# A change to a kernel

A Trainium2 kernel in raw Bass. Each change is traced through the code before it is run; then its result is given, and at the end why.

## The inputs

From the reference program:

~~~python
D_MODEL = 1024
BATCH = 1
SEQ = 256
DEPTH = 1
DEC_BATCH = 8
DEC_SEQ = 1
PAST_LEN = 2048
PAGE_SIZE = 128
POOL_WIDTH = 1024
POOL_WINDOWS = (2, 4, 8, 16)
POOL_GROUPS = len(POOL_WINDOWS)
POOL_GROUP_WIDTH = POOL_WIDTH // POOL_GROUPS
POOL_BUF = max(POOL_WINDOWS) - 1
RET_HEADS = 4
RET_QK_DIM = D_MODEL // RET_HEADS
RET_V_DIM = 2 * D_MODEL // RET_HEADS
RET_QK_WIDTH = RET_HEADS * RET_QK_DIM
RET_V_WIDTH = RET_HEADS * RET_V_DIM
RET_CHUNK = 128
ROPE_BASE = 10000.0
IN_SIZES = (POOL_WIDTH, RET_QK_WIDTH, RET_QK_WIDTH, RET_V_WIDTH, RET_V_WIDTH, D_MODEL, D_MODEL)
IN_WIDTH = sum(IN_SIZES)
IN_SPLITS = tuple(int(s) for s in np.cumsum(IN_SIZES)[:-1])
N_EXPERTS = 32
TOP_K = 4
D_EXPERT = D_MODEL
SWIGLU_LIMIT = 7.0
SWIGLU_ALPHA = 1.702
N_MOD = 6
EPS = 1e-6
kernel_name = "pool_retention_moe_adaln_decode_step"
_drawn_inputs = setup_inputs
def setup_inputs(seed: int = 0) -> dict:
    key = jax.random.key(seed)
    ks = jax.random.split(key, 24)
    f32 = jnp.float32
    D, E, F = D_MODEL, N_EXPERTS, D_EXPERT
    def nrm(k, shape, scale):
        return jax.random.normal(k, shape, f32) * scale
    return {
        "x_prompt": nrm(ks[0], (BATCH, SEQ, D), 1.0),
        "x_sample": nrm(ks[1], (DEC_BATCH, DEC_SEQ, D), 1.0),
        "c_prompt": nrm(ks[2], (BATCH, D), 1.0),
        "c_sample": nrm(ks[3], (DEC_BATCH, D), 1.0),
        "state_pool": nrm(ks[4], (DEPTH, DEC_BATCH, POOL_BUF, POOL_WIDTH), 1.0),
        "state_ret": nrm(ks[5], (DEPTH, DEC_BATCH, RET_HEADS, RET_QK_DIM, RET_V_DIM), 1.0),
        "w_ada": nrm(ks[6], (DEPTH, D, N_MOD * D), 0.5 * D ** -0.5),
        "b_ada": nrm(ks[7], (DEPTH, N_MOD * D), 0.02),
        "norm1_g": 1.0 + nrm(ks[8], (DEPTH, D), 0.1),
        "w_in": nrm(ks[9], (DEPTH, D, IN_WIDTH), D ** -0.5),
        "w_pool": nrm(ks[10], (DEPTH, POOL_GROUPS, POOL_GROUP_WIDTH, POOL_GROUP_WIDTH), POOL_GROUP_WIDTH ** -0.5),
        "pool_scale": 1.0 + nrm(ks[11], (DEPTH, POOL_WIDTH), 0.1),
        "w_up_pool": nrm(ks[12], (DEPTH, POOL_WIDTH, D), POOL_WIDTH ** -0.5),
        "w_up_ret": nrm(ks[13], (DEPTH, RET_V_WIDTH, D), RET_V_WIDTH ** -0.5),
        "w_out": nrm(ks[14], (DEPTH, D, D), D ** -0.5),
        "norm2_g": 1.0 + nrm(ks[15], (DEPTH, D), 0.1),
        "w_router": nrm(ks[16], (DEPTH, D, E), D ** -0.5),
        "b_router": nrm(ks[17], (DEPTH, E), 0.01),
        "w_expert_in": nrm(ks[18], (DEPTH, E, D, 2 * F), D ** -0.5),
        "b_expert_in": nrm(ks[19], (DEPTH, E, 2 * F), 0.01),
        "w_expert_out": nrm(ks[20], (DEPTH, E, F, D), F ** -0.5),
        "b_expert_out": nrm(ks[21], (DEPTH, E, D), 0.01),
        "final_norm_g": 1.0 + nrm(ks[22], (D,), 0.1),
    }
def setup_inputs(seed=0):
    import zlib
    import numpy as np
    out = dict(_drawn_inputs(seed))
    spreads = {}
    factors = {'pool_scale': 2.763, 'b_router': 7.716, 'b_expert_in': 29.991, 'b_expert_out': 36.611}
    for name, (base, spread) in spreads.items():
        noise = np.random.default_rng([zlib.crc32(name.encode()), seed]).standard_normal(out[name].shape)
        drawn = base * np.exp(spread * noise) if base else spread * noise
        out[name] = __import__('jax').numpy.asarray(drawn.astype(out[name].dtype))
    for name, factor in factors.items():
        out[name] = (out[name] * factor).astype(out[name].dtype)
    return out
~~~

## The kernel

This version passes the check below. Parts that the changes do not touch are left out, as marked.

~~~python
from contextlib import ExitStack
import numpy as np
import concourse.bass as bass
from concourse import mybir
F32 = mybir.dt.float32
F32R = mybir.dt.float32r
BF16 = mybir.dt.bfloat16
U32 = mybir.dt.uint32
I32 = mybir.dt.int32
ALU = mybir.AluOpType
ACT = mybir.ActivationFunctionType
AX = mybir.AxisListType.X
P = 128
D = 1024
KC = D // P
TP, TS = 256, 8
T = TP + TS
# ... lines 18 to 25 left out
E = 32
TOPK = 4
# ... lines 28 to 50 left out
ITEMS = E + T * TOPK // SLOTS
# ... lines 52 to 100 left out
def trunk_kernel(nc, x_prompt, x_sample, c_prompt, c_sample, state_pool, state_ret, w_ada, b_ada, norm1_g, w_in,
# ... lines 102 to 107 left out
    with ctx:
        top = [(nc.sbuf_base + 63) // 64 * 64]
        def at(name, shape, offset, dt=F32):
            return nc.alloc_sbuf_tensor_at(name, shape, dt, offset=offset)
        def size(shape, dt=F32):
            return (int(np.prod(shape[1:])) * (2 if dt == BF16 else 4) + 31) // 32 * 32
        def new(name, shape, dt=F32):
            t = at(name, shape, top[0], dt)
            top[0] += size(shape, dt)
            return t
        dead_at = top[0] + 4 * CONST["ones"][0]
        ct = new("ct", [P, CONST_W])
        xT = new("xT", [P, KC, T])
# ... lines 121 to 125 left out
        sq_at = top[0]
        sq = new("sq", [P, 2, T])
        u_tail = new("u_tail", [P, KC, BUF + TS])
        outer_sum = new("outer_sum", [P, KC, TS])
        dead_end = top[0]
        ring_at = top[0]
        ring = [new(f"ring{s}", [P, KC, COL]) for s in range(RING)]
        work = top[0]
        projT = new("projT", [P, NCH, T])
        h_at = top[0]
        hT = new("hT", [P, KC, T])
        v_at = top[0]
        vtok = new("vtok", [P, 3, HEADS * VD])
        misc = top[0]
        top[0] += 2 * 4096
        c_at = top[0]
        scoresT = new("scoresT", [P, 2, TP + P])
        s_stage_at = top[0]
        s_stage = new("s_stage", [P, 2, VD])
        q_mask = new("q_mask", [P, 2 * HEADS, TS, TS])
        assert top[0] <= nc.sbuf_usable_end, (top[0], nc.sbuf_usable_end)
        xtok = at("xtok", [P, 3, D], v_at)
        rows72 = at("rows72", [72, P], v_at + 12288)
        crow = at("crow", [NB, D], v_at + 12800)
        csil = at("csil", [NB, D], v_at + 16896)
        cT = at("cT", [P, KC, GROUP], c_at)
        gate_at = work + G0 * T * 4
        ext = at("ext", [P, KC, EXT], gate_at)
        sum2 = at("sum2", [P, KC, EXT], gate_at + size([P, KC, EXT]))
        sum4 = at("sum4", [P, 6, EXT], gate_at + 2 * size([P, KC, EXT]))
        spool = at("spool", [TS * BUF, D], gate_at + size([P, KC, EXT]))
        rot_a = at("rot_a", [P, HEADS, T], gate_at)
        rot_b = at("rot_b", [P, HEADS, T], gate_at + size([P, HEADS, T]))
        w_mix = at("w_mix", [P, KC, POOL_GW], gate_at + 16 * T * 4)
        extS = at("extS", [P, KC, TS, 16], gate_at + 23936)
        u_rows = at("u_rows", [BUF + TS, D], gate_at + 28032)
        v_split = at("v_split", [96, HEADS * VD], gate_at + 28 * T * 4, BF16)
        sel_split = at("sel_split", [96, TS * P], sq_at, BF16)
        v_half = at("v_half", [TS, D], gate_at + 25344, BF16)
        vslot = at("vslot", [P, KC, COL], v_at)
        o_rows = at("o_rows", [TS, HEADS * VD], v_at + 16384)
        o_rs = at("o_rs", [P, HEADS, T], v_at + 16384)
        mod_stage = [at("mod_stage0", [P, COL], work)] + [at(f"mod_stage{b}", [P, COL], s_stage_at + 2048 * (b - 1)) for b in (1, 2)]
        b_rows = [at(f"b_rows{b}", [P, COL], misc + 2048 * b) for b in range(2)]
        kdec = at("kdec", [P, 2, D], misc)
        o_sq = [at(f"o_sq{b}", [P, 4, T], misc + b * size([P, 4, T])) for b in range(2)]
        outer = at("outer", [P, 2, 2, VD], misc)
        mergedT = projT[:, K0:K0 + KC, :]
        top[0] = work
        moe_ring = list(ring) + [new(f"moe_ring{s}", [P, KC, COL]) for s in range(RING, CHUNKS)]
        bsplit = new("bsplit", [96, 2 * D], BF16)
        routew = new("routew", [P, KC, E])
        rbias = new("rbias", [P, E])
        bsplit_out = new("bsplit_out", [96, D], BF16)
        assert top[0] <= work + (G0 + 16) * T * 4
        top[0] = work + (G0 + 16) * T * 4
        xs = at("xs", [P, KC, T], top[0])
# ... lines 183 to 189 stand in the diff
        glu_l = new("glu_l", [2 * SLOTS, COL])
        glu_s = new("glu_s", [2 * SLOTS, COL])
        ostage = new("ostage", [SLOTS, D])
        assert top[0] <= h_at
        top[0] = h_at
        sh_first = new("sh_first", [TS, D])
        sh_sample = new("sh_sample", [TS, D])
        lin = at("lin", [2 * SLOTS, COL], h_at)
        assert top[0] <= v_at
        rows_at = top[0] = v_at
        rows = new("rows", [P, 3, D])
        assert top[0] <= v_at + 12544
        top[0] = v_at + 12544
        over_n = new("over_n", [E, OVERS])
        item_n = new("item_n", [E, 1])
        item_nb = new("item_nb", [E, P])
        cum_i = new("cum_i", [P, E], I32)
        item_due = new("item_due", [E, ITEMS + 1])
        item_e = new("item_e", [P, ITEMS + 1])
        item_live = new("item_live", [P, ITEMS + 1])
        item_base = new("item_base", [P, ITEMS + 1])
        item_i = new("item_i", [P, ITEMS + 1], I32)
        assert top[0] <= v_at + 14848
        top[0] = v_at + 14848
        gate_side = new("gate_side", [P, QUARTER])
        last_i = new("last_i", [P, 1], I32)
        gate_sample = new("gate_sample", [SIDES * TS, QUARTER])
        out_rows = new("out_rows", [P, QUARTER])
        gated = new("gated", [P, QUARTER])
        slot_rows = new("slot_rows", [P, TP])
        slot_samples = new("slot_samples", [P, SIDES * TS])
        sample_sum = new("sample_sum", [SIDES * TS, QUARTER])
        slot_f = new("slot_f", [P, 1])
        zero_h = new("zero_h", [P, COL], BF16)
        gate_all = new("gate_all", [P, D])
        assert top[0] <= v_at + 27136
        top[0] = v_at + 27136
        sample_rows = new("sample_rows", [SIDES * TS, QUARTER])
        top[0] = v_at + 27136 + size([NB, D])
        g_final = new("g_final", [P, D])
        lt = new("lt", [2 * E, 3 * P])
        rb = new("rb", [P, 3, E])
        sw = new("sw", [NB, E])
        up_a = at("up_a", [P, T], top[0])
        up_b = at("up_b", [P, T], top[0] + size([P, T]))
        picked = new("picked", [P, 3, P])
        bias_sel = new("bias_sel", [96, SLOTS], BF16)
        slot_v = new("slot_v", [P, 3, E, 2])
        rankm = new("rankm", [P, 3, E])
        slot_u = new("slot_u", [P, 1], U32)
        slots_u = new("slots_u", [P, ITEMS + 1], U32)
        slots_w = new("slots_w", [P, ITEMS + 1])
        logits = new("logits", [P, 3, E])
        top8 = new("top8", [P, 3, 8])
        idx8 = new("idx8", [P, 3, 8], U32)
        idxf = new("idxf", [P, 3, 8])
        wk = new("wk", [P, 3, TOPK])
# ... lines 247 to 249 left out
        maskt = new("maskt", [P, 3, E])
# ... lines 251 to 253 left out
        mask_h = new("mask_h", [P, 3, E], BF16)
        sh_q = new("sh_q", [P, QUARTER])
        assert top[0] <= nc.sbuf_usable_end, (top[0], nc.sbuf_usable_end)
        b_full = at("b_full", [96, 2 * D], v_at + 16384)
        b_full_out = at("b_full_out", [96, D], work + (G0 + 16) * T * 4)
        b_part = at("b_part", [96, D], work + G0 * T * 4)
        b_half = at("b_half", [96, D], work + G0 * T * 4 + size([96, D]), BF16)
        y_out = [at(f"y_out{t}", [P, D], ring_at + 4096 * t) for t in range(3)]
        y_in = [at(f"y_in{t}", [P, D], rows_at + 4096 * t) for t in range(2)]
        y_sq = [at(f"y_sq{t}", [P, D], ring_at + 12288 + 4096 * t) for t in range(3)]
# ... lines 264 to 290 left out
        sq_ready, sq_summed = sem("sq_ready"), sem("sq_summed")
# ... lines 292 to 314 left out
        route_in, bias_in, mask_sum = sem("route_in"), sem("bias_in"), sem("mask_sum")
# ... lines 316 to 319 left out
        xs_ready, xs_sample, xs_used = sem("xs_ready"), sem("xs_sample"), sem("xs_used")
# ... lines 321 to 459 left out
        def _(pe):
# ... lines 461 to 476 left out
            def sum_squares(base):
                for k in range(KC):
                    pe.wait_ge(sq_ready, base + k + 1)
                    nc.tensor.matmul(ps[:, 6, 0:T], ones, sq[:, k % 2, :], start=(k == 0), stop=(k == KC - 1)).then_inc(sq_summed, 1)
# ... lines 481 to 683 left out
                        mm.then_inc(in_ready, 1)
                        between(p, j)
            def shifts_routed():
                pe.wait_ge(route_in, 32)
                for k in range(KC):
                    mm = nc.tensor.matmul(ps[0:NB, 4, 0:E], modT[:, 24 + k, :], routew[:, k, :], start=(k == 0), stop=(k == KC - 1))
                mm.then_inc(shift_routed, 1)
            def shifts_spread():
                pe.wait_ge(sw_ready, 1)
                for t, (t0, n) in enumerate(TILES):
                    mm = nc.tensor.matmul(ps[0:n, 7, t * E:(t + 1) * E], const("selc", NB)[:, t0:t0 + n], sw[:], start=True, stop=True)
                mm.then_inc(spread_rows, 1)
            def up_bank(i):
                if i < 4:
                    pe.wait_ge(gate_taken, 4 * (IN_BLOCKS - PLAIN - 1) + i + 1)
                else:
                    pe.wait_ge(up_taken, i - 3)
                return i % 4
            for j in range(2):
                a = (ring[2], ring[1])[j]
                pe.wait_ge(loaded[2 - j], 16 * (slot_loads[2 - j] + 1))
                for m in range(4):
                    bank = up_bank(4 * j + m)
                    for k in range(KC):
                        mm = nc.tensor.matmul(ps[:, bank, 0:T], a[:, k, m * P:(m + 1) * P], projT[:, Q0 + k, :], start=(k == 0), stop=(k == KC - 1))
                    mm.then_inc(up_ready, 1)
            pe.wait_ge(o_normed, 1)
            for j in range(2):
                b0, b1 = ((ring[0], vslot), (ring[2], ring[1]))[j]
                for m in range(4):
                    n = 4 * j + m
                    bank = up_bank(KC + n)
                    if n == 0:
                        pe.wait_ge(loaded[0], 16 * (slot_loads[0] + 1))
                    elif n == 4:
                        pe.wait_ge(loaded[2], 16 * (slot_loads[2] + 2))
                    for k in range(KC):
                        mm = nc.tensor.matmul(ps[:, bank, 0:T], b0[:, k, m * P:(m + 1) * P], projT[:, V0 + k, :], start=(k == 0), stop=False)
                    mm.then_inc(up_ready, 1)
                    if n == 0:
                        pe.wait_ge(v_loaded, 16)
                    elif n == 4:
                        pe.wait_ge(loaded[1], 16 * (slot_loads[1] + 2))
                    for k in range(KC):
                        mm = nc.tensor.matmul(ps[:, bank, 0:T], b1[:, k, m * P:(m + 1) * P], projT[:, V0 + KC + k, :], start=False, stop=(k == KC - 1))
                    mm.then_inc(up_ready, 1)
                    if n == 1:
                        shifts_routed()
                    elif n == 2:
                        shifts_spread()
            pe.wait_ge(up_taken, 2 * KC)
            pe.wait_ge(rows_back, 16 * 6)
            pe.wait_ge(rb_taken, 1)
            def scaled_turned(k):
                pe.wait_ge(xs_ready, k + 1)
                pe.wait_ge(xs_sample, k + 1)
                pe.wait_ge(sq_ready, KC + k + 1)
                nc.tensor.matmul(ps[0:E, 6, 0:T], routew[:, k, :], xs[:, k, :], start=(k == 0), stop=(k == KC - 1))
                nc.tensor.matmul(ps[E:2 * E, 6, 0:T], ones[:, 0:E], sq[:, k % 2, :], start=(k == 0), stop=(k == KC - 1)).then_inc(xs_used, 1)
                for t in range(2):
                    turn(ps[:, 2 * t + k // 4, (k % 4) * P:(k % 4 + 1) * P], xs[:, k, t * P:(t + 1) * P])
                if k == KC - 1:
                    pe.wait_ge(x1_ready, KC - 1)
                for c in {3: range(4), KC - 1: range(4, KC)}.get(k, ()):
                    turn(ps[0:TS, 7 if c < 4 else 4, (c % 4) * P:(c % 4 + 1) * P], xs[:, c, TP:T])
            for j in range(2):
                w = (ring[0], vslot)[j]
                if j == 0:
                    pe.wait_ge(loaded[0], 16 * (slot_loads[0] + 2))
                else:
                    pe.wait_ge(v_loaded, 32)
                for m in range(4):
                    n = 4 * j + m
                    if n >= 2:
                        pe.wait_ge(x1_ready, n - 1)
                    for k in range(KC):
                        mm = nc.tensor.matmul(ps[:, 4 + n % 2, 0:T], w[:, k, m * P:(m + 1) * P], mergedT[:, k, :], start=(k == 0), stop=(k == KC - 1))
                    mm.then_inc(out_ready, 1)
                    if n >= 1:
                        scaled_turned(n - 1)
            scaled_turned(KC - 1)
            pe.wait_ge(lt_ready, 1)
            for t in range(3):
                mm = turn(ps[:, 5, t * 2 * E:(t + 1) * 2 * E], lt[:, t * P:(t + 1) * P])
            mm.then_inc(lt_turned, 1)
            COUNTS, ENDS, END = 0, 1, 1 + E
            pe.wait_ge(mask_sum, 1)
            for t in range(3):
                for k in range(t + 1):
                    mm = nc.tensor.matmul(ps[:, 5, t * E:(t + 1) * E], upper_h[:] if k == t else ones_h[:], mask_h[:, k, :],
                                          start=(k == 0), stop=(k == t))
            mm.then_inc(ranked, 1)
            pe.wait_ge(rows_ready, 2)
            for t in range(3):
                mm = nc.tensor.matmul(ps[0:E, 6, COUNTS:COUNTS + 1], mask_h[:, t, :], ones_h[:, 0:1], start=(t == 0), stop=(t == 2))
            mm.then_inc(counted, 1)
            def ends_counted():
                pe.wait_ge(items_summed, 1)
                for last, table in ((False, "upper"), (True, "ident")):
                    nc.tensor.matmul(ps[:, 6, ENDS:ENDS + E], item_nb[:], const(table, E)[:, 0:E], start=not last, stop=last)
                for last, table in ((False, "upper"), (True, "ident")):
                    mm = nc.tensor.matmul(ps[0:E, 6, END:END + 1], const(table, E)[:, 0:E], item_nb[:, 0:1], start=not last, stop=last)
                mm.then_inc(counted, 1)
            def items_due():
                pe.wait_ge(dues_ready, 1)
                nc.tensor.matmul(ps[:, 1, DUES:DUES + ITEMS + 1], ones[0:E], item_due[:], start=True, stop=True)
                nc.tensor.matmul(ps[:, 1, BASES:BASES + ITEMS + 1], item_nb[:], item_due[:], start=True, stop=True).then_inc(dues_summed, 1)
            def sums_begun():
                for g in range(SIDES):
                    nc.tensor.matmul(ps[:, ACC + g, :], zero_h[:, 0:P], zero_h[:], start=True, stop=False)
                    for t in range(2):
                        for k in range(2):
                            nc.tensor.matmul(ps[:, ACC + g, t * QUARTER + k * P:t * QUARTER + (k + 1) * P], xT[:, 2 * g + k, t * P:(t + 1) * P], ident, start=False, stop=False)
# ... lines 797 to 846 left out
            def turn_hidden(q):
                pe.wait_ge(act_ready, q + 1)
                pe.sem_inc(paced, 1)
# ... lines 850 to 925 left out
            pe.sem_inc(paced, 1)
            for h in range(2):
                nc.tensor.matmul(ps[0:TS, h, :], zero_h[:, 0:TS], zero_h[:], start=True, stop=False)
            for k in range(KC):
                nc.tensor.matmul(ps[0:TS, k // 4, (k % 4) * P:(k % 4 + 1) * P], xT[:, k, TP:T], ident, start=False, stop=False)
# ... lines 931 to 936 left out
        def _(act_e):
# ... lines 938 to 947 left out
            for k in range(KC):
                act_e.wait_ge(x_turned, k + 1)
                nc.scalar.copy(xT[:, k, :], ps[:, k % 4, 0:T]).then_inc(x_copied, 1)
            def squares(base):
                for k in range(KC):
                    if k >= 2:
                        act_e.wait_ge(sq_summed, base + k - 1)
                    nc.scalar.activation(sq[:, k % 2, :], xT[:, k, :], ACT.Square).then_inc(sq_ready, 1)
# ... lines 956 to 998 left out
                act_e.wait_ge(mix_ready, n + 1)
                if n == 0:
                    act_e.wait_ge(mask_ready, 1)
                nc.scalar.activation(projT[:, Q0 + n, :], ps[:, 6, 0:T], ACT.Copy, scale=vecT[:, 64 + n:65 + n]).then_inc(mix_taken, 1)
            def square_heads(first):
                act_e.wait_ge(so_copied, 1)
                for h in (first, first + 1):
                    if h >= 2:
                        act_e.wait_ge(o_summed, h - 1)
                    nc.scalar.activation(o_sq[h % 2][:], projT[:, V0 + 4 * h:V0 + 4 * h + 4, :], ACT.Square).then_inc(o_squared, 1)
            for p in range(IN_BLOCKS):
                first = 4 * IN_ORDER[p]
                if p == PLAIN:
                    act_e.wait_ge(pool_done, 1)
                    act_e.wait_ge(rotated, 2)
                elif p == PLAIN + 4:
                    act_e.wait_ge(pooled_s, 1)
                    act_e.wait_ge(tail_stored, 48)
                    act_e.wait_ge(mix_ready, KC)
                for j in range(4):
                    if p < PLAIN and j % 2 == 0:
                        act_e.wait_ge(in_ready, 4 * p + j + 1)
                        nc.scalar.copy(projT[:, first + j, :], ps[:, j, 0:T]).then_inc(even_taken, 1)
                    elif p >= PLAIN:
                        act_e.wait_ge(in_ready, 4 * p + j + 1)
                        nc.scalar.activation(projT[:, first + j, :], ps[:, j, 0:T], ACT.Silu if p < PLAIN + 4 else ACT.Sigmoid).then_inc(gate_taken, 1)
                    if (p, j) == (8, 2):
                        take_keys()
                    elif (p, j) == (8, 3):
                        take_values(0, 4)
                    elif (p, j) == (9, 0):
                        take_values(4, 6)
                    elif (p, j) == (9, 1):
                        take_values(6, 9)
                    elif (p, j) == (10, 0):
                        take_values(9, 12)
                    elif (p, j) in HEADS_AT:
                        for n in HEADS_AT[p, j]:
                            take_retained(2 * n)
                    elif (p, j) in STATE_AT:
                        i = STATE_AT.index((p, j))
                        make_outer(2 * i)
                        make_outer(2 * i + 1)
                        if i < KC:
                            take_mixed(i)
                    elif (p, j) == (17, 1):
                        square_heads(0)
                    elif (p, j) == (17, 2):
                        square_heads(2)
            act_e.wait_ge(var_ready, 2)
            nc.scalar.activation(o_rs[:], o_rs[:], ACT.Sqrt).then_inc(std_ready, 1)
            act_e.wait_ge(bias_split, 1)
            for k in range(KC):
                act_e.wait_ge(x1_ready, k + 1)
# ... lines 1053 to 1059 stand in the diff
            for t in range(2):
                for h in range(2):
                    nc.scalar.activation(rows[:, t, h * COL:(h + 1) * COL], ps[:, 2 * t + h, :], ACT.Copy, scale=rstd3[:, t:t + 1]).then_inc(rows_ready, 1)
            act_e.wait_ge(exp_in, 1)
            nc.scalar.activation(wk[:], wk[:], ACT.Exp).then_inc(exp_out, 1)
            act_e.sem_inc(eo_taken, 1)
            def take_gathered(q):
                act_e.wait_ge(xg_turned, q + 1)
                nc.scalar.copy(xgT[:].rearrange("p a s -> p (a s)"), ps[:, 3, 0:2 * P]).then_inc(xgT_ready, 1)
            def squash(q, last=False):
                act_e.wait_ge(chunk_used[3], q + 1)
                nc.scalar.copy(lin[:], ps[2 * SLOTS:P, 0, :]).then_inc(lin_ready, 1)
                act_e.wait_ge(lin_ready, q + 1)
                act_e.sem_inc(hidden_taken, 1)
                if not last:
                    take_gathered(q + 1)
                act_e.wait_ge(glu_ready, q + 1)
                nc.scalar.activation(glu_s[:], glu_g[:], ACT.Sigmoid, scale=ALPHA).then_inc(sig_ready, 1)
            def take_hidden(q):
                act_e.wait_ge(act_turned, q + 1)
                nc.scalar.copy(actT[:].rearrange("p a s -> p (a s)"), ps[:, 3, 2 * P:2 * P + 8 * SLOTS]).then_inc(act_taken, 1)
            def take_outward(q):
                act_e.wait_ge(chunk_used[5], q + 1)
                act_e.wait_ge(rows_free, q + 1)
                act_e.wait_ge(slots_taken, SLOT_STEPS * q + SLOT_STEPS)
                for g in range(SIDES):
                    side = slice(SLOTS * g, SLOTS * (g + 1))
                    mv = nc.scalar.activation(ostage[:, g * QUARTER:(g + 1) * QUARTER], ps[side, 2, 0:QUARTER], ACT.Copy, scale=slots_w[side, bass.ds(q, 1)])
                mv.then_inc(eo_taken, 1)
            take_gathered(0)
            def take_scaled(q):
                act_e.wait_ge(chunk_used[5], q + 1)
                act_e.wait_ge(slots_taken, SLOT_STEPS * q + SLOT_STEPS)
                nc.scalar.activation(out_rows[:], ps[:, 2, 0:QUARTER], ACT.Copy, scale=slots_w[:, bass.ds(q, 1)]).then_inc(eo_taken, 1)
            act_e.wait_ge(moe_cleared, 32)
            act_e.wait_ge(routes_ready, 1)
            prev = act_e.value_load(last_i[0:1, 0:1], min_val=E - 2, max_val=ITEMS - 2)
            squash(0)
            with act_e.Fori(1, prev) as q:
                take_hidden(q - 1)
                take_outward(q - 1)
                squash(q)
            take_hidden(prev - 1)
            take_scaled(prev - 1)
            squash(prev)
            take_hidden(prev)
            take_scaled(prev)
            squash(prev + 1, True)
            take_hidden(prev + 1)
            take_scaled(prev + 1)
            def square_rows(t):
                n = TILES[t][1]
                act_e.wait_ge(combined, SUM_ROWS if t < 2 else SUM_ALL)
                nc.scalar.activation(cut_rows(y_sq[t][0:n], t), summed(t), ACT.Square, accum_out=small[0:n, 2 + t:3 + t]).then_inc(y_squared, 1)
# ... lines 1114 to 1125 left out
        def _(dve):
            done = [0]
            def step(ins):
                done[0] += 1
                ins.then_inc(dve_step, 1)
                dve.wait_ge(dve_step, done[0])
            tt, ts, stt, cp = nc.vector.tensor_tensor, nc.vector.tensor_scalar, nc.vector.scalar_tensor_tensor, nc.vector.tensor_copy
            step(nc.vector.memset(cT[:], 0.0))
            dve.wait_ge(c_turned, 1)
            cp(cT[:, :, 0:NB], ps[:, 7, 0:KC * NB].rearrange("p (k n) -> p k n", n=NB)).then_inc(c_copied, 1)
            dve.wait_ge(vec_turned, 1)
            cp(vecT[:], ps[:, 6, 0:72]).then_inc(vec_copied, 1)
            def norm(h, base):
                dve.wait_ge(sq_summed, base + KC)
                ts(rstd[:], ps[:, 6, 0:T], 1.0 / D, EPS, ALU.mult, ALU.add).then_inc(var_ready, 1)
                dve.wait_ge(std_ready, 1)
                step(nc.vector.reciprocal(rstd[:], rstd[:]))
                step(tt(h[:], xT[:], over(rstd[:], KC), ALU.mult))
            def modulate_samples(h, scale, shift0):
                step(tt(h[:, :, TP:T], h[:, :, TP:T], scale[:, :, 1:NB], ALU.mult))
# ... lines 1146 to 1149 left out
            def stage_rows(b, ready):
                dve.wait_ge(ada_ready, ready)
                if b == 0:
                    cp(mod_stage[b][:], ps[:, 4 + b, :]).then_inc(ada_staged, 1)
# ... lines 1154 to 1156 left out
            def take_columns(b):
# ... lines 1158 to 1162 left out
                else:
                    cp(mod, turned).then_inc(mod_ready, 1)
# ... lines 1165 to 1167 left out
            stt(scale1[:], modT[:, 8:16, :], 1.0, each(vecT[:, 48:56], NB), ALU.add, ALU.mult).then_inc(normed, 1)
            dve.wait_ge(normed, 1)
            modulate_samples(hT, scale1, 0)
            def take_block(p, j):
                dve.wait_ge(in_ready, 4 * p + j + 1)
                cp(projT[:, 4 * IN_ORDER[p] + j, :], ps[:, j, 0:T]).then_inc(odd_taken, 1)
            def rotate(first, scale):
# ... lines 1175 to 1177 left out
                stt(rot_a[:], x2, scale, sin, ALU.mult, ALU.mult).then_inc(dve_step, 1)
                stt(rot_b[:], x1, scale, sin, ALU.mult, ALU.mult).then_inc(dve_step, 1)
                done[0] += 2
                dve.wait_ge(dve_step, done[0])
                stt(x1, x1, scale, cos, ALU.mult, ALU.mult).then_inc(dve_step, 1)
                stt(x2, x2, scale, cos, ALU.mult, ALU.mult).then_inc(dve_step, 1)
# ... lines 1184 to 1189 left out
                dve.sem_inc(rotated, 1)
# ... lines 1191 to 1204 left out
            tt(q_mask[:],
               projT[:, Q0:Q0 + KC, TP:T].unsqueeze(3).broadcast_to([P, KC, TS, TS]),
               const("eye8").rearrange("p (a b) -> p a b", b=TS).unsqueeze(1).broadcast_to([P, KC, TS, TS]), ALU.mult).then_inc(mask_ready, 1)
            for g, w in enumerate(WINDOWS):
                sums = outer_sum[:, 2 * g:2 * g + 2, :]
                step(nc.vector.tensor_reduce(sums, extS[:, 2 * g:2 * g + 2, :, 16 - w:16], AX, ALU.add))
                ins = stt(projT[:, U0 + 2 * g:U0 + 2 * g + 2, TP:T], sums, 1.0 / w, projT[:, U0 + 2 * g:U0 + 2 * g + 2, TP:T], ALU.mult, ALU.subtract)
                step(ins)
            dve.sem_inc(pooled_s, 1)
# ... lines 1214 to 1221 left out
            step(stt(scale2[:], modT[:, 32:40, :], 1.0, each(vecT[:, 56:64], NB), ALU.add, ALU.mult))
            take_block(8, 1)
            for g in range(2):
                dve.wait_ge(tail_turned, g + 1)
                cp(u_rows[:, g * COL:(g + 1) * COL], ps[0:BUF + TS, 5 + g, :]).then_inc(tail_copied, 1)
            take_block(8, 3)
            take_block(9, 1)
            def take_scores(h):
# ... lines 1230 to 1233 left out
                tt(scoresT[:, h % 2, 0:TP], ps[:, 7, 0:TP], dec, ALU.mult).then_inc(score_taken, 1)
                tt(scoresT[:, h % 2, TP:TP + P], ps[:, 7, TP:TP + P], dec[:, 0:P], ALU.mult).then_inc(score_taken, 1)
            def take_state(n):
# ... lines 1237 to 1239 left out
                cp(s_stage[:, n % 2, :], ps[:, 4, :]).then_inc(state_taken, 1)
            def split_high(i):
# ... lines 1242 to 1245 left out
                step(cp(high, rest))
                step(tt(rest, rest, high, ALU.subtract))
                step(cp(v_half[:], rest))
            def split_low(i):
                rest, cols = vtok[0:TS, 2, i * D:(i + 1) * D], slice(i * D, (i + 1) * D)
                step(cp(v_split[GROUP:GROUP + TS, cols], v_half[:]))
                step(tt(rest, rest, v_half[:], ALU.subtract))
                step(cp(v_split[2 * GROUP:2 * GROUP + TS, cols], rest))
                dve.sem_inc(values_split, 1)
# ... lines 1255 to 1272 left out
            for n in range(TS * HEADS):
# ... lines 1274 to 1278 left out
                stt(at_h, at_h, GAMMA[h], outer[:, n % 2], ALU.mult, ALU.add).then_inc(s_updated, 1)
# ... lines 1280 to 1282 left out
            for h in range(HEADS):
                cp(o_rows[:, h * VD:(h + 1) * VD], ps[GROUP * h:GROUP * h + TS, 7, :]).then_inc(so_rows, 1)
            dve.wait_ge(so_turned, 1)
            cp(projT[:, V0:V0 + 16, TP:T], ps[:, 6, 0:16 * TS].rearrange("p (c t) -> p c t", t=TS)).then_inc(so_copied, 1)
            for h in range(HEADS):
                dve.wait_ge(o_squared, h + 1)
                step(tt(o_sq[h % 2][:, 0:2, :], o_sq[h % 2][:, 0:2, :], o_sq[h % 2][:, 2:4, :], ALU.add))
                tt(o_sq[h % 2][:, 0, :], o_sq[h % 2][:, 0, :], o_sq[h % 2][:, 1, :], ALU.add).then_inc(o_added, 1)
            dve.wait_ge(o_summed, HEADS)
            ts(o_rs[:], ps[:, 4:8, 0:T], 1.0 / VD, EPS, ALU.mult, ALU.add).then_inc(var_ready, 1)
            def take_pool_branch(first, end):
                for n in range(first, end):
                    dve.wait_ge(up_ready, n + 1)
                    dve.wait_ge(gate_taken, 4 * (IN_BLOCKS - PLAIN))
                    tt(projT[:, U0 + n, :], ps[:, n % 4, 0:T], projT[:, GA0 + n, :], ALU.mult).then_inc(up_taken, 1)
            def scale_heads(first, end):
                for h in range(first, end):
                    step(tt(projT[:, V0 + 4 * h:V0 + 4 * h + 4, :], projT[:, V0 + 4 * h:V0 + 4 * h + 4, :], over(o_rs[:, h, :], 4), ALU.mult))
            dve.wait_ge(gate_taken, 16)
            step(tt(projT[:, V0:V0 + 16, :], projT[:, V0:V0 + 16, :], projT[:, G0:G0 + 16, :], ALU.mult))
            take_pool_branch(0, 1)
            dve.wait_ge(std_ready, 2)
            step(nc.vector.reciprocal(o_rs[:, 0:2, :], o_rs[:, 0:2, :]))
            take_pool_branch(1, 2)
            scale_heads(0, 2)
            take_pool_branch(2, 3)
            step(nc.vector.reciprocal(o_rs[:, 2:4, :], o_rs[:, 2:4, :]))
            take_pool_branch(3, 4)
            scale_heads(2, 4)
            dve.sem_inc(o_normed, 1)
            take_pool_branch(4, KC)
            dve.wait_ge(up_taken, KC)
            for n in range(KC):
                dve.wait_ge(up_ready, KC + 2 * (n + 1))
                step(tt(up_b[:], ps[:, n % 4, 0:T], projT[:, GB0 + n, :], ALU.mult))
                step(tt(mergedT[:, n, :], projT[:, U0 + n, :], up_b[:], ALU.add))
                dve.sem_inc(up_taken, 1)
                if n == 1:
                    dve.wait_ge(shift_routed, 1)
                    tt(sw[:], ps[0:NB, 4, 0:E], rbias[0:NB], ALU.add).then_inc(sw_ready, 1)
                elif n == 2:
                    step(cp(upper_h[:], const("upper")))
                    step(cp(ones_h[:], ones))
                    dve.wait_ge(rows_back, 16 * 6)
                    step(tt(sh_sample[:], sh_sample[:], sh_first[:], ALU.subtract))
                    step(nc.vector.memset(rb[:], 0.0))
                    step(nc.vector.memset(lt[:], 0.0))
                    dve.wait_ge(spread_rows, 1)
                    step(cp(rb[:, 0:2, :], ps[:, 7, 0:2 * E].rearrange("p (t e) -> p t e", t=2)))
                    step(cp(rb[0:TS, 2, :], ps[0:TS, 7, 2 * E:3 * E]))
                    dve.sem_inc(rb_taken, 1)
            dve.wait_ge(bias_split, 1)
            for n in range(KC):
                dve.wait_ge(out_ready, n + 1)
                if n >= 1:
                    dve.wait_ge(x1_ready, n)
                step(tt(up_a[:, 0:TS], ps[:, 4 + n % 2, TP:T], modT[:, 16 + n, 1:NB], ALU.mult))
# ... lines 1340 to 1345 stand in the diff
            dve.wait_ge(lt_turned, 1)
            turned = ps[:, 5, 0:6 * E].rearrange("p (t e) -> p t e", t=3)
            ts(rstd3[:], turned[:, :, E], 1.0 / D, EPS, ALU.mult, ALU.add).then_inc(var_ready, 1)
            dve.wait_ge(std_ready, 3)
            step(nc.vector.reciprocal(rstd3[:], rstd3[:]))
            dve.sem_inc(rstd3_ready, 1)
            step(tt(logits[:], turned[:, :, 0:E], each(rstd3[:], E), ALU.mult))
            step(tt(logits[:], logits[:], rb[:], ALU.add))
            for t in range(3):
                step(nc.vector.max(top8[:, t, :], logits[:, t, :]))
            step(tt(wk[:], top8[:, :, 0:TOPK], top8[:, :, 0:1].broadcast_to([P, 3, TOPK]), ALU.subtract))
            dve.sem_inc(exp_in, 1)
            for t in range(3):
                step(nc.vector.max_index(idx8[:, t, :], top8[:, t, :], logits[:, t, :]))
            step(cp(idxf[:], idx8[:]))
# ... lines 1361 to 1369 stand in the diff
            dve.sem_inc(hidden_taken, 2)
            for t in range(3):
                ts(picked[:, t, :], const("slot"), rankm[:, t, 0:1], None, ALU.is_equal).then_inc(picked_ready, 1)
            for h in range(2):
                cols = slice(h * COL, (h + 1) * COL)
                stt(rows[0:TS, 2, cols], ps[0:TS, (7, 4)[h], :], rstd3[0:TS, 2:3], sh_sample[:, cols], ALU.mult, ALU.add).then_inc(last_rows_ready, 1)
            dve.wait_ge(counted, 1)
            step(ts(over_n[:], const("over", E), ps[0:E, 6, 0:1], None, ALU.is_lt))
            step(nc.vector.tensor_reduce(item_n[:], over_n[:], AX, ALU.add))
            step(ts(item_nb[:], ones[0:E], item_n[:, 0:1], 1.0, ALU.mult, ALU.add))
            dve.sem_inc(items_summed, 1)
            dve.wait_ge(xg_ready, 1)
            tt(xg[:], ps[:, 1, 0:QUARTER], sh_q[:], ALU.add).then_inc(xg_taken, 1)
            dve.wait_ge(counted, 2)
            step(ts(item_due[:], const("iota", E)[:, 0:ITEMS + 1], ps[0:E, 6, 1 + E:2 + E], None, ALU.is_ge))
            step(cp(cum_i[:], ps[:, 6, 1:1 + E]))
            dve.wait_ge(moe_cleared, 32)
            step(nc.vector.memset(zero_h[:], 0.0))
            step(ts(last_i[:], ps[:, 6, E:1 + E], -2.0, None, ALU.add))
            dve.sem_inc(dues_ready, 1)
            dve.wait_ge(exp_out, 1)
            step(nc.vector.tensor_reduce(wsum[:], wk[:], AX, ALU.add))
            step(nc.vector.reciprocal(wsum[:], wsum[:]))
            step(tt(wk[:], wk[:], each(wsum[:], TOPK), ALU.mult))
            step(tt(product[:], onehot[:], wk[:].unsqueeze(3).broadcast_to(shape), ALU.mult))
            step(nc.vector.tensor_reduce(slot_v[:, :, :, 1], product[:].rearrange("p t k e -> p t e k"), AX, ALU.add))
            step(tt(slot_v[:, :, :, 0], maskt[:], each(const("slotval"), E), ALU.mult))
            dve.wait_ge(dues_summed, 1)
            order = const("iota")[:, 0:ITEMS + 1]
            step(ts(item_live[:], ps[:, 1, DUES:DUES + ITEMS + 1], float(E), None, ALU.is_lt))
            step(tt(item_e[:], ps[:, 1, DUES:DUES + ITEMS + 1], item_live[:], ALU.mult))
            step(cp(item_i[:], item_e[:]))
            step(tt(item_base[:], order, ps[:, 1, BASES:BASES + ITEMS + 1], ALU.subtract))
            step(stt(item_base[:], item_base[:], float(SLOTS), item_live[:], ALU.mult, ALU.mult))
            dve.sem_inc(routes_ready, 1)
            prev = dve.value_load(last_i[0:1, 0:1], min_val=E - 2, max_val=ITEMS - 2)
            def choose(q, e):
                for t in range(3):
                    ts(picked[:, t, :], const("slot"), item_base[:, bass.ds(q, 1)], rankm[:, t, bass.ds(e, 1)], ALU.add, ALU.is_equal).then_inc(picked_ready, 1)
            def take_slots(q, at_q):
                dve.wait_ge(slots_ready, q + 1)
                ts(slots_u[:, at_q], ps[:, 1, QUARTER:QUARTER + 1], const("skip"), None, ALU.add).then_inc(slots_taken, 1)
                cp(slots_w[:, at_q], ps[:, 1, QUARTER + 1:QUARTER + 2]).then_inc(slots_taken, 1)
            def take_gathered(q):
                dve.wait_ge(xg_ready, q + 1)
                tt(xg[:], ps[:, 1, 0:QUARTER], sh_q[:], ALU.add).then_inc(xg_taken, 1)
            def make_act(q):
                dve.wait_ge(chunk_used[3], q + 1)
                ts(glu_g[:], ps[0:2 * SLOTS, 0, :], LIMIT, None, ALU.min).then_inc(glu_ready, 1)
                dve.wait_ge(lin_ready, q + 1)
                ts(glu_l[:], lin[:], LIMIT, -LIMIT, ALU.min, ALU.max).then_inc(glu_step, 1)
                dve.wait_ge(glu_ready, q + 1)
                dve.sem_inc(hidden_taken, 1)
                dve.wait_ge(glu_step, 2 * q + 1)
                stt(glu_l[:], glu_l[:], 1.0, glu_g[:], ALU.add, ALU.mult).then_inc(glu_step, 1)
                dve.wait_ge(glu_step, 2 * q + 2)
                dve.wait_ge(sig_ready, q + 1)
                tt(act[:], glu_l[:], glu_s[:], ALU.mult).then_inc(act_ready, 1)
# ... lines 1428 to 1435 left out
            def spread_slots(q):
                step(cp(slot_f[:], slots_u[:, bass.ds(q, 1)]))
# ... lines 1438 to 1442 left out
            def gate_outward(q):
                dve.wait_ge(eo_taken, q + 2)
                tt(gated[:], out_rows[:], gate_side[:], ALU.mult).then_inc(sum_fed, 1)
# ... lines 1446 to 1461 left out
            dve.sem_inc(sum_fed, 1)
# ... lines 1463 to 1465 left out
            for t in range(2):
                tt(y_in[t][:], y_in[t][:], gate_all[:], ALU.mult).then_inc(sum_fed, 1)
# ... lines 1468 to 1471 left out
            dve.sem_inc(sum_fed, 1)
            spread_slots(prev + 1)
            gate_outward(prev + 1)
            def variance(t):
                dve.wait_ge(y_squared, t + 1)
                ts(small[:, 5 + t:6 + t], small[:, 2 + t:3 + t], 1.0 / D, EPS, ALU.mult, ALU.add).then_inc(var_ready, 1)
            def finish_rows(t):
# ... lines 1479 to 1481 left out
                stt(cut_rows(y_out[t][0:n], t), summed(t), small[0:n, 5 + t:6 + t], cut_rows(g_final[0:n], t), ALU.mult, ALU.mult).then_inc(y_ready, 1)
            add_samples(2)
            tt(sample_sum[:], sample_sum[:], gate_sample[:], ALU.mult).then_inc(sum_fed, 1)
# ... lines 1485 to 1491 left out
        def _(pool):
            done = [0]
            def step(ins):
                done[0] += 1
                ins.then_inc(pool_step, 1)
                pool.wait_ge(pool_step, done[0])
            tt, ts, cp = nc.gpsimd.tensor_tensor, nc.gpsimd.tensor_scalar, nc.gpsimd.tensor_copy
# ... lines 1499 to 1508 left out
            step(cp(ext[:, :, PAD:EXT], projT[:, U0:U0 + KC, 0:TP]))
            step(cp(u_tail[:], projT[:, U0:U0 + KC, T - BUF - TS:T]))
            step(cp(extS[:, :, :, BUF], projT[:, U0:U0 + KC, TP:T]))
# ... lines 1512 to 1515 left out
            for g, sums in enumerate((sum2[:, 0:2], sum4[:, 0:2], sum2[:, 4:6], sum4[:, 4:6])):
                w = sums[:, :, PAD:EXT]
                step(tt(w, w, over(const("cntinv")[:, g * TP:(g + 1) * TP], 2), ALU.mult))
                step(tt(projT[:, U0 + 2 * g:U0 + 2 * g + 2, 0:TP], w, ext[:, 2 * g:2 * g + 2, PAD:EXT], ALU.subtract))
            pool.sem_inc(pool_done, 1)
# ... lines 1521 to 1531 left out
            cp(sel_split[:], const("sel", 96)).then_inc(split_prepared, 1)
# ... lines 1533 to 1554 left out
            for full, dst in ((b_full[:, 0:D], bsplit[:, 0:D]), (b_full[:, D:2 * D], bsplit[:, D:2 * D]), (b_full_out[:], bsplit_out[:])):
                high = b_half[:]
                step(cp(high, full))
                step(cp(dst[0:32], high[0:32]))
                step(tt(b_part[:], full, high, ALU.subtract))
                step(cp(high, b_part[:]))
                step(cp(dst[32:64], high[32:64]))
                step(tt(full, b_part[:], high, ALU.subtract))
                step(cp(dst[64:96], full[64:96]))
            pool.sem_inc(bias_split, 1)
# ... lines 1565 to 1568 left out
            pool.sem_inc(rows_free, 1)
            pool.wait_ge(mask_sum, 1)
            first = const("eye96", 96)[:, 0:1].broadcast_to([96, SLOTS])
            cp(bias_sel[:], first).then_inc(bias_sel_ready, 1)
            cp(bias_out[:], first).then_inc(out_bias_ready, 1)
# ... lines 1574 to 1581 left out
            def bias_column(dst, e, ready):
                column = const("eye96", 96)[:, bass.ds(e, 1)]
                cp(dst[:], column.broadcast_to([96, SLOTS])).then_inc(ready, 1)
            def scatter(q, here):
                pool.wait_ge(eo_taken, q + 2)
                pool.sem_inc(paced, 1)
                cp(slot_u[:], slots_u[:, bass.ds(q, 1)]).then_inc(slot_u_ready, 1)
                bias_column(bias_out, here, out_bias_ready)
                pool.wait_ge(slot_u_ready, q + 1)
                pool.sem_inc(paced, 1)
# ... lines 1592 to 1595 left out
                pool.sem_inc(rows_free, 1)
            second = pool.value_load(item_i[0:1, 1:2], min_val=0, max_val=E - 1)
            pool.wait_ge(chunk_used[0], 1)
            pool.sem_inc(paced, 1)
            bias_column(bias_sel, second, bias_sel_ready)
            with pool.Fori(1, prev) as q:
# ... lines 1602 to 1604 left out
                pool.sem_inc(paced, 1)
# ... lines 1606 to 1610 left out
            pool.sem_inc(paced, 1)
            bias_column(bias_sel, last, bias_sel_ready)
            pool.wait_ge(eo_taken, prev + 1)
            pool.sem_inc(paced, 1)
            bias_column(bias_out, before, out_bias_ready)
            pool.wait_ge(xg_ready, prev + 2)
            pool.sem_inc(paced, 1)
# ... lines 1618 to 1622 left out
            pool.sem_inc(paced, 1)
# ... lines 1624 to 1644 left out
~~~

## The check

Each version is built for the chip and then run in the instruction-level simulator with its race detector on. The run must end, and the outputs must be finite and agree with the reference within bounds. A version can fail by a data race, a semaphore race, a deadlock, NaN or inf, wrong values, a read of memory that it has not written, or a refusal by the build. The simulator fills memory that was never written with NaN and refuses most reads of bytes that still belong to an earlier tile.

## Change 1, to the kernel above

~~~diff
--- before.py
+++ after.py
@@ -183,7 +183,8 @@
         xg = new("xg", [P, QUARTER])
         xgT = new("xgT", [P, 2, SIDES * SLOTS])
         actT = new("actT", [P, 4, 2 * SLOTS])
-        onehot = at("onehot", [P, 3, TOPK, E], top[0])
+        onehot = at("onehot", [P, 3, TOPK, E], top[0], BF16)
+        pairs = at("pairs", [P, 3, 2, E], top[0] + size([P, 3, TOPK, E], BF16), BF16)
         act = new("act", [2 * SLOTS, COL])
         product = at("product", [P, 3, TOPK, E], top[0])
         glu_g = new("glu_g", [2 * SLOTS, COL])
@@ -1053,7 +1054,8 @@
                 if k >= 2:
                     act_e.wait_ge(xs_used, k - 1)
                 nc.scalar.activation(xs[:, k, 0:TP], xT[:, k, 0:TP], ACT.Copy, scale=scale2[:, k, 0:1]).then_inc(xs_ready, 1)
-                nc.scalar.activation(sq[:, k % 2, :], xT[:, k, :], ACT.Square).then_inc(sq_ready, 1)
+                if k < KC - 1:
+                    nc.scalar.activation(sq[:, k % 2, :], xT[:, k, :], ACT.Square).then_inc(sq_ready, 1)
             act_e.wait_ge(var_ready, 3)
             nc.scalar.activation(rstd3[:], rstd3[:], ACT.Sqrt).then_inc(std_ready, 1)
             act_e.wait_ge(rstd3_ready, 1)
@@ -1340,6 +1342,9 @@
                 step(stt(xT[:, n, 0:TP], ps[:, 4 + n % 2, 0:TP], modT[:, 16 + n, 0:1], xT[:, n, 0:TP], ALU.mult, ALU.add))
                 tt(xT[:, n, TP:T], xT[:, n, TP:T], up_a[:, 0:TS], ALU.add).then_inc(x1_ready, 1)
                 dve.wait_ge(x1_ready, n + 1)
+                if n == KC - 1:
+                    dve.wait_ge(xs_used, KC - 2)
+                    tt(sq[:, n % 2, :], xT[:, n, :], xT[:, n, :], ALU.mult).then_inc(sq_ready, 1)
                 tt(xs[:, n, TP:T], xT[:, n, TP:T], scale2[:, n, 1:NB], ALU.mult).then_inc(xs_sample, 1)
             dve.wait_ge(xs_used, KC)
             cp(lt[:, 0:T], ps[0:2 * E, 6, 0:T]).then_inc(lt_ready, 1)
@@ -1361,9 +1366,10 @@
             shape = [P, 3, TOPK, E]
             step(tt(onehot[:], const("iota3").rearrange("p (t e) -> p t e", t=3).unsqueeze(2).broadcast_to(shape),
                     idxf[:, :, 0:TOPK].unsqueeze(3).broadcast_to(shape), ALU.is_equal))
-            step(nc.vector.tensor_reduce(maskt[:], onehot[:].rearrange("p t k e -> p t e k"), AX, ALU.add))
-            step(cp(mask_h[:], maskt[:]))
-            dve.sem_inc(mask_sum, 1)
+            step(tt(pairs[:], onehot[:, :, 0:2, :], onehot[:, :, 2:4, :], ALU.add))
+            tt(mask_h[:], pairs[:, :, 0, :], pairs[:, :, 1, :], ALU.add).then_inc(mask_sum, 1)
+            dve.wait_ge(mask_sum, 1)
+            step(cp(maskt[:], mask_h[:]))
             dve.wait_ge(ranked, 1)
             step(stt(rankm[:], ps[:, 5, 0:3 * E].rearrange("p (t e) -> p t e", t=3), SKIP, maskt[:], ALU.add, ALU.mult))
             step(ts(rankm[:], rankm[:], -SKIP, None, ALU.add))
~~~

### Trace

1. The hunks in order.
 - Allocation: `onehot` becomes BF16 at `top[0]`. New `pairs` [P,3,2,E] BF16 sits behind it. `act` and `product` start at the same `top[0]`.
 - Scalar queue: the Square into `sq[:, k % 2, :]` runs only for k = 0..6, so `sq_ready` gets 7 increments there instead of 8.
 - Vector queue, n = 7: a wait on `xs_used` for 6, then a multiply into `sq[:, 1, :]` incrementing `sq_ready`.
 - Vector queue, mask: the reduce is replaced by two adds (`pairs`, then `mask_h`). `mask_sum` moves onto the second add, and `maskt` is copied from `mask_h` afterwards.

2. Bytes of the overlay. `onehot` takes 3·4·32·2 = 768 bytes and `pairs` 3·2·32·2 = 384, so they end at 1152. `act` is 512 fp32 values, 2048 bytes, and `product` is 1536 bytes. Both new arrays therefore lie inside the space `act` already reserves, and the total does not grow.

3. Writers of the new names. `pairs` reads `onehot` after a `step`, which increments `dve_step` and waits for it. `mask_h` reads `pairs` after another `step`. The copy to `maskt` follows `dve.wait_ge(mask_sum, 1)`, and the only printed increment of `mask_sum` is on the `mask_h` add. All values are 0, 1 or a sum of distinct one-hots, which is exact in BF16. The adds are ordinary two-input operations in SBUF, not reductions. This closes.

4. Who depended on `maskt` being complete at `mask_sum`? PE waits `mask_sum` and reads `mask_h`, written by the signalling instruction. Pool waits `mask_sum` and writes `bias_sel` and `bias_out`. The printed readers of `maskt` (`rankm`, `slot_v`) are on the vector queue after `step(cp(maskt[:], mask_h[:]))`. PE then writes bank 5 ranks. The vector reads of bank 5 (`logits`) finished under a `step` earlier. Closed.

5. Does `product` still survive sharing an address with `onehot`? `step(tt(product[:], onehot[:], ...))` writes element i at bytes 4i..4i+3, and `onehot` element i is at bytes 2i..2i+1. Element i of the product therefore covers `onehot` elements 2i and 2i+1, which for i ≥ 1 have not yet been read by an ascending stream. With 384 elements, writing element 100 destroys elements 200 and 201. Formerly both arrays were fp32 and each write covered only its own input. On a streaming engine this gives wrong routing weights. The Trainium skill's VectorE page warns that partly overlapping operands do not behave as if read all at once. Whether the simulator reads the whole operand before writing is not shown, so this is a possible wrong-value fault, late in the kernel.

6. Data hazards of the moved square. At n = 7 the vector queue has waited `x1_ready` for 8, so `xT[:, 7, :]` is complete. Buffer `sq[:, 1, :]` was last read by PE in `scaled_turned(5)`, which increments `xs_used` to 6, and `dve.wait_ge(xs_used, KC - 2)` waits for 6. That read is finished. The scalar write of k = 5 preceded it through `sq_ready`. So the write itself is ordered. Both inputs are the same SBUF slice, so they start in one quadrant.

7. Semaphore values on `sq_ready`. The first norm leaves 8 (KC). In the second phase the scalar queue raises it by one for k = 0..6, to 15 in total, and the vector queue adds one more, to 16. PE waits `pe.wait_ge(sq_ready, KC + k + 1)`: 9 for k = 0, 12 for k = 3, 15 for k = 6, 16 for k = 7. The total agrees, so no wait starves.

8. Can the vector increment arrive before the scalar increment for k = 6? The vector one needs `out_ready` 8, `x1_ready` 8 and `xs_used` 6.
 - `xs_used` 6 comes from `scaled_turned(5)`, which needed `sq_ready` 14, that is scalar squares up to k = 5.
 - `out_ready` 8 comes from the matmul group n = 7, issued after `scaled_turned(5)` (called at n = 6) and before `scaled_turned(6)`. Its own wait is `x1_ready` for 6.
 - The `x1_ready` increments are the vector queue's own.
 None of these depends on the scalar square for k = 6. That square needs `x1_ready` 7 and `xs_used` 5, and it stands behind the scaled copy into `xs[:, 6, 0:TP]` on its queue.

9. Consequence at PE for k = 6. `sq_ready` stands at 14 after k = 5. The next increment may be the scalar one (square 6 in `sq[:, 0, :]`) or the vector one (square 7 in `sq[:, 1, :]`). Either raises it to 15 and meets `pe.wait_ge(sq_ready, KC + k + 1)`. Do the sibling waits close this? `pe.wait_ge(xs_ready, 7)` is met by the scaled copy, issued before the square on the scalar queue, so it does not cover the square. `pe.wait_ge(xs_sample, 7)` is met by the vector queue at n = 6. Nothing closes it. The Trainium skill's overview says the engines run in parallel and synchronise only through semaphores, so no other order exists between the two increments.

10. In the kernel before the change all printed increments of `sq_ready` were in the scalar queue, one per square in order, so each threshold named exactly one instruction. The ambiguity is new. If the vector increment came first, PE would read `sq[:, 0, :]` while square 6 is being written, holding square 4, so a data race follows from the same cause. For k = 7 the threshold 16 needs both increments and is sound.

11. Other places. The scalar queue's waits `xs_used` k − 1 remain for k = 7, guarding only the scaled copy now. `cp(lt...)` waits `xs_used` 8 as before. No cycle: the vector wait for 6 is fed by `scaled_turned(5)`, which needs `x1_ready` and `xs_sample` no higher than 6.

12. Weighing. The threshold of 15 on `sq_ready` can be met by increments of two unordered engines on every schedule's happens-before relation, even if the usual timing lets the scalar square come first. It is met before the overlap of `product` and `onehot`, which may or may not show in values. The data race on `sq[:, 0, :]` is the consequence of the same wait. The forecast is a semaphore race at PE's wait for k = 6.

Verdict before the run: it fails with a semaphore race (chance of passing: 6 in 100).

### Result

The version failed with a semaphore race.

~~~text
SemaphoreRace: DVE (I-4670) increments semaphore 132:sq_ready from 15 to 16 and is not ordered after PE (I-2612)'s wait for it >= 15, which can be met by Activation (I-4025) (incremented it to 15) and also by this update: on hardware the wait may pass after either.
~~~

## Trying a fix

Step 9 found it: PE (I-2612) waits for 15, meant for Activation (I-4025)'s square 6, while DVE (I-4670)'s square 7 can also supply 15. DVE must wait for `sq_ready` 15 first. Separately, `product` leaves `onehot`'s bytes, against step 5's overlap.

~~~diff
--- before.py
+++ after.py
@@ -187,5 +187,5 @@
         pairs = at("pairs", [P, 3, 2, E], top[0] + size([P, 3, TOPK, E], BF16), BF16)
         act = new("act", [2 * SLOTS, COL])
-        product = at("product", [P, 3, TOPK, E], top[0])
+        product = at("product", [P, 3, TOPK, E], top[0] - size([2 * SLOTS, COL]) + size([P, 3, TOPK, E], BF16))
         glu_g = new("glu_g", [2 * SLOTS, COL])
         glu_l = new("glu_l", [2 * SLOTS, COL])
@@ -1345,4 +1345,5 @@
                 if n == KC - 1:
                     dve.wait_ge(xs_used, KC - 2)
+                    dve.wait_ge(sq_ready, 2 * KC - 1)
                     tt(sq[:, n % 2, :], xT[:, n, :], xT[:, n, :], ALU.mult).then_inc(sq_ready, 1)
                 tt(xs[:, n, TP:T], xT[:, n, TP:T], scale2[:, n, 1:NB], ALU.mult).then_inc(xs_sample, 1)
~~~

Before DVE's increment only Activation can bring `sq_ready` to 15, so the increment to 16 follows those PE counted. Activation's square 6 needs `x1_ready` 7 and `xs_used` 5, both already reached, so no cycle forms. `product` now spans bytes 768 to 2304, past `onehot`, over dead `pairs` and 256 bytes of `glu_g`, which DVE writes only later. The main risk left is a left-out early user of `glu_g`, or another hidden fault. Chance of passing: 87 in 100.

The patched version passed the check.

The pass confirms that `dve.wait_ge(sq_ready, 2 * KC - 1)` closes the race; it was not run on a chip. The wait cures the fault. It gives up the freedom of square 7 to run before square 6. "`product` leaves `onehot`'s bytes" is false: `act = new(...)` had already moved `top[0]` 2048 bytes on, so they never overlapped. That hunk is needless, puts `product` over part of `act` as well, and was not tested alone.

## Why change 1 failed

The deciding rule is that an increment which a wait did not count is safe when it is ordered after that wait, or after the increments that the wait counted. DVE's increment was ordered after neither. In the kernel before the change Activation alone, in queue order, made the second-phase increments.

A chip could be harmed (not run): the overview page says engines synchronise only through semaphores, so PE could read `sq[:, 0, :]` before square 6 is complete.

The trace in hindsight. The forecast rests on step 9, with step 8 showing the two increments unordered; the message names the same wait and engines.

Step 5 is false in "The Trainium skill's VectorE page warns that partly overlapping operands do not behave as if read all at once": that text covers single-source operations in two-port modes, saying they do not act as one ascending loop, whereas `product` comes from a two-input `tensor_tensor`. Steps 1, 5 and 12 are also false about the addresses: in the failing version `act = new("act", [2 * SLOTS, COL])` moves `top[0]` past `act` before `product` is placed, so `product` lies over `glu_g` and shares no byte with `onehot`, and the wrong-value fault of step 5 cannot arise. In the patched version `product` starts right after `onehot`, still without a shared byte.

The pass clears the mask adds and the moved square's ordering in the simulator.

To carry over. When one of a series of increments moves to another engine, check each earlier threshold on that semaphore: if the moved increment is ordered neither after that wait nor after the increments that the wait counts, it can meet the wait in place of the intended one.
